# A change to a kernel

A Trainium2 kernel in raw Bass for eight cores. Each change is traced through the code before it is run; then its result is given, and at the end why.

## The inputs

From the reference program:

~~~python
D_MODEL = 1024
BATCH = 32
SEQ = 2048
DEPTH = 1
MIX_WIDTH = D_MODEL
POOL_WIDTH = MIX_WIDTH // 2
POOL_WINDOWS = (2, 4, 8, 16)
POOL_GROUPS = len(POOL_WINDOWS)
POOL_CH = POOL_WIDTH // POOL_GROUPS
SGU_WIDTH = MIX_WIDTH - POOL_WIDTH
SGU_HEADS = 4
SGU_HD = SGU_WIDTH // SGU_HEADS
CHUNK = 128
IN_COLS = POOL_WIDTH + 2 * SGU_WIDTH
D_FF = int(math.ceil((8 * D_MODEL / 3) / 256) * 256)
LN_EPS = 1e-5
DEEPNORM_ALPHA = float((2.0 * DEPTH) ** 0.25)
DEEPNORM_BETA = float((8.0 * DEPTH) ** -0.25)
kernel_name = "hybrid_pool_sgu_deepnorm_layer"
def setup_inputs(seed: int = 0) -> dict:
    key = jax.random.key(seed)
    ks = jax.random.split(key, 16)
    f32 = jnp.float32
    def nrm(k, shape, scale):
        return jax.random.normal(k, shape, f32) * scale
    return {
        "x": jax.random.normal(ks[0], (BATCH, SEQ, D_MODEL), f32),
        "w_in": nrm(ks[1], (DEPTH, D_MODEL, IN_COLS), D_MODEL ** -0.5),
        "pool_w": nrm(ks[2], (DEPTH, POOL_GROUPS, POOL_CH, POOL_CH), POOL_CH ** -0.5),
        "pool_scale": 1.0 + nrm(ks[3], (DEPTH, POOL_WIDTH), 0.1),
        "sgu_ln_g": 1.0 + nrm(ks[4], (DEPTH, SGU_WIDTH), 0.01),
        "sgu_ln_b": nrm(ks[5], (DEPTH, SGU_WIDTH), 0.01),
        "sgu_w": nrm(ks[6], (DEPTH, SGU_HEADS, CHUNK, CHUNK), CHUNK ** -0.5),
        "sgu_b": 1.0 + nrm(ks[7], (DEPTH, SGU_HEADS, CHUNK), 0.01),
        "w_out": nrm(ks[8], (DEPTH, MIX_WIDTH, D_MODEL), MIX_WIDTH ** -0.5 * DEEPNORM_BETA),
        "ln1_g": 1.0 + nrm(ks[9], (DEPTH, D_MODEL), 0.01),
        "ln1_b": nrm(ks[10], (DEPTH, D_MODEL), 0.01),
        "w_gate_up": nrm(ks[11], (DEPTH, D_MODEL, 2 * D_FF), D_MODEL ** -0.5),
        "w_down": nrm(ks[12], (DEPTH, D_FF, D_MODEL), D_FF ** -0.5 * DEEPNORM_BETA),
        "ln2_g": 1.0 + nrm(ks[13], (DEPTH, D_MODEL), 0.01),
        "ln2_b": nrm(ks[14], (DEPTH, D_MODEL), 0.01),
    }
~~~

## The kernel

This version passes the check below. Parts that the changes do not touch are left out, as marked.

~~~python
import numpy as np
from contextlib import ExitStack
import concourse.bass as bass
import concourse.mybir as mybir
from concourse.bass_utils import run_bass_kernel_spmd
F32 = mybir.dt.float32
F16 = mybir.dt.float16
AF = mybir.ActivationFunctionType
ALU = mybir.AluOpType
N_CORES = 8
D = 1024
SEQ = 2048
TOK = 4 * SEQ
T = 1024
NT = TOK // T
DFF = 2816
NJ = DFF // 128
NH = NJ // 2
ALPHA = float(2.0 ** 0.25)
EPS = 1e-5
WINDOWS = (2, 4, 8, 16)
class Once:
    def __init__(self, engine):
        self.engine = engine
        self.seen = {}
    def wait_ge(self, sem, value):
        if self.seen.get(sem.name, 0) < value:
            self.seen[sem.name] = value
            self.engine.wait_ge(sem, value)
SEMAPHORES = (
    "pv pp pu pg pgu pdn po pset "
    "av ap au as1 as2 as4 al1 al2 aq az afold "
    "dws dpw dBsg dbs dba dzv dsc dyl dcw dM dg1 dg2 ds1 da2 dm2 da1 dm1 dT dsum ddn das dnm1 dnm2 "
    "dx1 dy1 dx2 dy2 do dA "
    "qset qhalo qpad qv1 qv2 qa1 qb1 qc1 qa2 qb2 qpr "
    "tr0 tr1 tsmall tsb twoutp twouts tnorm "
    "tx00 tx01 tx1 tw0 tw1 tw2 tw3 tw4 tw5 tsin tsout"
).split()
GATE_HEAD = ((1, 0), (2, 0), (1, 1), (1, 2), (2, 1), (6, 0), (6, 1), (5, 0), (7, 0), (3, 0), (4, 0), (2, 2),
             (5, 1), (7, 1), (6, 2), (3, 1), (4, 1))
GATE_STEP = ((1, 0), (5, 1), (2, 0), (7, 1), (6, 0), (3, 1), (4, 1))
GATE_UP = GATE_HEAD + tuple((p, c - d) for c in range(3, NJ + 1) for p, d in GATE_STEP if c - d < NJ)
GATE_UP_AT = {x: i + 1 for i, x in enumerate(GATE_UP)}
N_GU = len(GATE_UP)
GU_BLOCK = {1: 0, 2: 1, 6: 2, 5: 3, 7: 4, 4: 5, 3: 6}
GU_SIDE = {1: "B11", 2: "B21", 6: "T2", 5: "T1", 7: "T3", 4: "T4", 3: "B22"}
GU_SUM = {5: 1, 7: 2, 6: 3, 3: 4}
HB = {"B11": 0, "B21": 1, "T3": 2, "B22": 3, "T1": 4, "T2": 5, "T4": 6}
XB = (5, 6, 7, 4)
YB = (0, 1, 2, 3)
PLAIN_BANKS = (5, 6, 7, 4, 0, 1, 2, 3)
KPARTS = ((0, 4), (4, 8), (8, 11))
KSPLIT = ((0, 2), (2, 4), (4, 6), (6, 8), (8, 10), (10, 11))
COVER = {0: (0, 1), 1: (1, 2, 3), 2: (3, 4, 5), 3: (5, 6)}
ENDS_ON = {0: 20, 1: 21, 2: 21, 3: 21, 4: 18, 5: 19, 6: 19}
IN_ORDER = (0, 1, 4, 5, 2, 3)
LAST = tuple(("dn", NT - 2, i) for i in range(9)) + tuple(("out", NT - 1, i) for i in range(4)) + tuple(
    ("dn", NT - 2, i) for i in range(9, 21))
LAST_SLOT = (4, 5, 6, 0, 1, 2, 3, 4, 5, 6, 0, 1, 2, 3, 0, 4, 5, 6, 1, 2, 3, 0, 4, 5, 6)
PREP_BUF = (0, 1, 2, 0, 1, 2, 0, 1, 0, 1, 0)
PREP_AT = (3, 5, 7, 9, 11, 13, 15, 17, 19)
def n_prep(q, k):
    return PREP_BUF[:k].count(q)
def n_gu(t, name, j):
    return t * N_GU + GATE_UP_AT[(name, j)]
def n_dn(t, phase, i):
    return (phase * 8 + i + 1) if t == 0 else 96 + 28 * (t - 1) + phase * 4 + i + 1
def n_plain(chunk):
    return 16 * ((1 if chunk % 6 == 5 else 2) + (2 if chunk >= 7 else 0))
def n_dd(t, i):
    return i + 1 if t == 0 else 16 + 28 * (t - 1) + i + 1
def n_q2(t, i):
    return 2 * t + i // 4 + 1 if t + 1 < NT or i < 4 else 2 * t + i - 2
def n_sq1(t, b):
    return 16 * t + b + 1 - (8 if t == NT - 1 else 0)
def n_sq2(t, i):
    return 16 * t + 9 + i + (8 if t == NT - 2 else 0)
def out_at(t, i):
    return (i // 8, i % 8) if t == NT - 1 else ((i // 4) % 2, i // 8 * 4 + i % 4)
def out_bank(t, i):
    return i % 4 if t == NT - 1 else i % 8
def row_slot(t, b):
    return b if b >= 4 or t % 2 == 0 else 8 + b
def chunk_table():
    at, had = {}, [0] * 7
    def put(key, slot):
        had[slot] += 1
        at[key] = (slot, had[slot])
    for t in range(NT):
        if t == NT - 2:
            for key, slot in zip(LAST, LAST_SLOT):
                put(key, slot)
            continue
        n = 21 if t else 12
        if t:
            for i in range(21):
                put(("dn", t, i), (4 + i) % 7)
        if t + 1 < NT:
            for i in range(4):
                put(("out", t + 1, i), (4 + n + i) % 7)
# ... lines 101 to 104 left out
CHUNK = chunk_table()
def build_nc():
    nc = bass.Bass("TRN2", target_bir_lowering=False)
    def din(name, shape):
        return nc.dram_tensor(name, list(shape), F32, kind="ExternalInput").ap()
# ... lines 110 to 127 left out
    w_gu_d = din("w_gate_up", [NJ, 128, 2048])
    w_dn_d = din("w_down", [NH, 128, 4, 512])
    cw_d = din("c_cw", [128, 4, 16])
    out_d = nc.dram_tensor("out", [TOK, D], F32, kind="ExternalOutput").ap()
    scr_gu = nc.dram_tensor("scr_gu", [NJ, 128, 3584], F16, kind="Internal").ap()
    scr_dn = nc.dram_tensor("scr_dn", [7, 128, NH * 512], F16, kind="Internal").ap()
    scr_in = nc.dram_tensor("scr_in", [6, 128, 2048], F16, kind="Internal").ap()
    scr_out = nc.dram_tensor("scr_out", [4, 128, 2048], F16, kind="Internal").ap()
    with ExitStack() as es:
        def sb(name, shape, dt):
            return es.enter_context(nc.sbuf_tensor("sb_" + name, list(shape), dt))
        aR = sb("a", [128, 2 * NJ * 512], F16)
        hT = sb("hT", [128, 7 * 2048], F16)
        H = sb("h", [128, 12, D], F32)
        M = sb("mix", [128, 8, T], F16)
        XS = sb("xs", [128, 8192], F16)
# ... lines 144 to 161 left out
        ps = es.enter_context(nc.psum_tensor("ps", [128, 8, 512], F32))
        S = {n: es.enter_context(nc.semaphore("s_" + n)) for n in SEMAPHORES}
        def several(name, n):
            return [es.enter_context(nc.semaphore(f"s_{name}{i}")) for i in range(n)]
# ... lines 166 to 172 left out
        def fv(region, byte_lo, n):
            return region[:, byte_lo // 2: byte_lo // 2 + 2 * n].bitcast(F32)
        def hv(region, byte_lo, n):
            return region[:, byte_lo // 2: byte_lo // 2 + n]
        def rw(s, lo=0, hi=2048):
            return ring[:, s * 2048 + lo: s * 2048 + hi]
        def rk4(s):
            return rw(s).rearrange("p (k c) -> p k c", k=4)
        def rk8(s):
            return rw(s).rearrange("p (k c) -> p k c", k=8)
# ... lines 183 to 186 left out
        A_HALF = NJ * 1024
        A11, A12, A21, A22 = 0, NH * 1024, A_HALF, A_HALF + NH * 1024
        E1 = 16384
        XP_O, XP_W, Y_O = 12288, 1280, 8192
        U_O, Z_O = A_HALF + 14336, A_HALF + 6144
# ... lines 192 to 199 left out
        def zrow(t, b):
            return hv(M2, b * 2048, D) if t == NT - 1 else z16[b]
        def hrow(t, b):
            return fv(XS, (b - 4) * 4096, D) if t == NT - 1 and b >= 4 else H[:, row_slot(t, b), :]
        def hTv(n, k0=0, k1=4):
            return hT[:, HB[n] * 2048 + k0 * 512: HB[n] * 2048 + k1 * 512]
        def h_side(n):
            return hTv(n).rearrange("p (k t) -> p k t", k=4)
# ... lines 208 to 212 left out
        def col(r, c):
            return st[:, r, c:c + 1]
        def cols(r0, n, c):
            return st[:, r0:r0 + n, c:c + 1]
        def row1(t, b):
            return (t % 2) * 8 + b
# ... lines 219 to 223 left out
        TMP = [tmp(t) for t in range(NT)]
        def a1v(j):
            return hv(aR, j * 1024, 512)
        def a2v(j):
            return hv(aR, A_HALF + j * 1024, 512)
# ... lines 229 to 233 left out
        def mixh(h, half):
            return M[:, 4 + h, half * 512:half * 512 + 512]
        def pe_program(e):
# ... lines 237 to 243 left out
            def in_slot(t, i):
                return 1 + i if t < 2 else CHUNK[("in", t, i)][0]
# ... lines 246 to 295 left out
            def in_stage(t):
                v_stage(t)
                p_stage(t)
                if t == 0:
                    for c in range(2):
                        u_stage(0, c, (2 * c, 2 * c + 1), [("ap", 2 * c + 1 + h) for h in range(2)])
                    setup()
                    u_stage(0, 2, (4, 5), (("afold", 8), ("afold", 1)))
                    u_stage(0, 3, (6, 7), (("afold", 2), ("afold", 3)))
                    return
                for c in range(4):
                    u_stage(t, c, (2 * c, 2 * c + 1), [("ap", 8 * t + 2 * c + 1 + h) for h in range(2)])
# ... lines 308 to 336 left out
            def out_stage(t):
                w.wait_ge(S["dM"], 4 * t + 4)
                for i in range(16):
                    dh, b = out_at(t, i)
                    w.wait_ge(S["dg2"], 8 * t + 4 * (b // 4) + 4)
                    if t == 0:
                        wv = [fold[:, dh * 2048:(dh + 1) * 2048], wouts[:, dh * 2048:(dh + 1) * 2048]]
                        w.wait_ge(S["afold"], 4 * dh + 4)
                        w.wait_ge(S["twouts"], 16)
                    else:
                        wv = []
                        for kh in range(2):
                            s, n = CHUNK[("out", t, dh * 2 + kh)]
                            w.wait_ge(t_chunk[s], 16 * n)
                            wv.append(rw(s))
                    if t == NT - 1 and i >= 4:
                        w.wait_ge(S["do"], 16 * t + i - 3)
                    elif t == NT - 1:
                        w.wait_ge(S["ddn"], n_dd(t - 1, 4 + i))
                    elif i >= 8:
                        w.wait_ge(S["do"], 16 * t + i - 7)
                    elif t == 0:
                        w.wait_ge(S["dg1"], i + 1)
                    elif t == 1:
                        w.wait_ge(S["ddn"], n_dd(0, 8 + (4, 5, 6, 7, 3, 0, 1, 2)[i]))
                    elif i < 4:
                        w.wait_ge(S["ddn"], n_dd(t - 1, 20 + i))
                    else:
                        w.wait_ge(S["ddn"], n_dd(t - 1, 24 + (3, 0, 1, 2)[i - 4]))
                    group(out_bank(t, i), [(M[:, k, b * 128:(b + 1) * 128], wv[k // 4][:, (k % 4) * 512:(k % 4) * 512 + 512])
                                  for k in range(8)]).then_inc(S["po"], 1)
# ... lines 368 to 419 left out
            def gate_up(t):
                k = 0
                for n, (name, j) in enumerate(GATE_UP):
                    product(t, name, j)
                    c = j if name in (1, 2, 6) else j + 1
                    if n >= len(GATE_HEAD) and name in (2, 3) and t + 1 < NT and k < 8:
                        bank = 5 + (7 - k) % 3
                        if k >= 3:
                            w.wait_ge(S["dg1"], 8 * (t + 1) + k - 2)
                        else:
                            w.wait_ge(S["au"], 8 * (t + 2))
                        gate(t + 1, k, bank)
                        k += 1
                    if c == NJ and t:
                        down(t, n - (N_GU - 4))
                    elif c == NJ:
                        plain_down(n - (N_GU - 4))
            def plain_down(n):
                chunk, b = n // 8, n % 8
                dh, k0 = chunk // 6, (chunk % 6) * 2
                k1 = min(k0 + 2, NH)
                s = (4 + chunk) % 7
                bank = PLAIN_BANKS[b]
                w.wait_ge(t_plain[s], n_plain(chunk))
                w.wait_ge(S["dm1" if b < 4 else "dm2"], k1 + NH)
                if chunk == 0:
                    if b < 3:
# ... lines 447 to 456 left out
                for k in range(k0, k1):
                    for x in range(2):
                        f = k + NH * (x if dh == 0 else 1 - x)
                        o = (b // 4) * A_HALF + f * 1024 + (b % 4) * 256
                        pairs.append((hv(aR, o, 128), rv[:, k - k0, x, :]))
                group(bank, pairs, k0 == 0, k1 == NH).then_inc(S["pdn"], 1)
            def down(t, n):
                phase, i = (0, n % 4) if n < 12 else ((n - 8) // 4, n % 4)
                k0, k1 = KPARTS[n // 4] if n < 12 else (0, NH)
                base = t - 1
                bank = (XB if phase in (0, 2, 4, 6) else YB)[i]
                for c in range(k0 // 4, (k1 + 3) // 4):
                    s, had = CHUNK[("dn", t, 3 * phase + c)]
                    w.wait_ge(t_chunk[s], 16 * had)
                if phase == 0:
                    src = hv(aR, A11, NH * 512)
                    w.wait_ge(S["dm1"], NJ * t + k1)
                    if k0 == 0 and i < 3:
                        w.wait_ge(S["dg1"], 8 * min(t + 2, NT))
                    elif k0 == 0:
                        w.wait_ge(S["ds1"], NJ * (t + 1))
                elif phase == 1:
                    src = hv(aR, A12, NH * 512)
                    w.wait_ge(S["dm1"], NJ * (t + 1))
                    w.wait_ge(S["al2"], NJ * (t + 1))
                    w.wait_ge(S["da1"], NJ * (t + 1))
                elif phase == 2:
                    src = hv(aR, A11, NH * 512)
                    w.wait_ge(S["das"], 24 * base + 18)
                    w.wait_ge(S["ddn"], n_dd(t, i))
                elif phase == 3:
                    src = hv(aR, A21, NH * 512)
                    if t + 2 == NT:
                        w.wait_ge(S["do"], 16 * (t + 1) + 13 + i)
                    else:
                        w.wait_ge(S["ddn"], n_dd(t, 4 + i))
                elif phase == 4:
                    src = hv(hT, E1, NH * 512)
                    w.wait_ge(S["ddn"], n_dd(t, 8 + i))
                elif phase == 5:
                    src = hv(aR, A22, NH * 512)
                    w.wait_ge(S["dm2"], NJ * (t + 1))
                    w.wait_ge(S["ddn"], n_dd(t, 12 + i))
                else:
                    src = hv(aR, A12, NH * 512)
                    w.wait_ge(S["das"], 24 * base + 24)
                    w.wait_ge(S["ddn"], n_dd(t, 16 + i))
                pairs = []
                for k in range(k0, k1):
                    s = CHUNK[("dn", t, 3 * phase + k // 4)][0]
                    pairs.append((src[:, k * 512 + i * 128: k * 512 + i * 128 + 128], rk4(s)[:, k % 4, :]))
                ins = group(bank, pairs, k0 == 0 and phase in (0, 1, 3), k1 == NH)
                if k1 == NH:
                    ins.then_inc(S["pdn"], 1)
            in_stage(0)
# ... lines 512 to 596 left out
            def gate_up(t):
                copy1(t, 0)
                copy1(t, 1)
                silu1(t, 0)
                silu1(t, 1)
                copy2(t, 0)
                copy2(t, 1)
                copy4(t, 0)
                copy1(t, 2)
                silu2(t, 0)
                silu1(t, 2)
                copy4(t, 1)
                copy2(t, 2)
                silu2(t, 1)
                for c in range(3, NJ + 1):
                    if c < NJ:
                        copy1(t, c)
                    copy4(t, c - 1)
                    if c < NJ:
                        silu1(t, c)
                        copy2(t, c)
                    silu2(t, c - 1)
                    if t == NT - 1 and c < 7:
                        square2(t - 1, c + 1)
            def in_stage(t):
                p = t - 1
                for b in range(8):
                    gelu_v(t, b)
                    if t and b >= 3:
                        normalise(p, b)
                for q in range(8):
                    copy_p(t, q)
                if t == 0:
                    for q in range(4):
                        gelu_u(0, q, q)
                    for i in range(8):
                        w.wait_ge(S["pset"], i + 2)
                        w.wait_ge(S["dzv"], 8)
                        e.activation(out=fold[:, i * 512:(i + 1) * 512], in_=ps[:, (5 + i) % 8, :],
                                     func=AF.Copy).then_inc(S["afold"], 1)
                    for q in range(4, 8):
                        gelu_u(0, q, q)
                    return
                for q in range(8):
                    gelu_u(t, q, q)
            def out_stage(t):
                if t:
                    for i in range(4, 8):
                        square2(t - 1, i)
                for b in range(4):
                    square1(t, b)
                for b in range(3):
                    normalise(t, b)
                for b in range(4, 8):
                    square1(t, b)
# ... lines 652 to 672 left out
        def dve_program(e):
            w = Once(e)
            def tt(out, in0, in1, op):
                return e.tensor_tensor(out=out, in0=in0, in1=in1, op=op)
# ... lines 677 to 692 left out
            def v_normal(t, b):
                w.wait_ge(S["qv2"], 4 * t + b // 2 + 1)
                e.tensor_scalar(out=zv[:, b, :], in0=gv[b % 4], scalar1=stv[:, b, 6:7], scalar2=stv[:, b, 9:10],
                                op0=ALU.subtract, op1=ALU.mult).then_inc(S["dzv"], 1)
            def pool_scan(t, g):
                odd, win = t % 2, WINDOWS[g]
                w.wait_ge(S["ap"], 8 * t + 2 * g + 2)
                w.wait_ge(S["qpad"], 4 * t + g + 1)
                w.wait_ge(S["dM"], 4 * t + g)
                if odd:
                    w.wait_ge(S["dyl"], 4 * (t // 2) + g + 1)
                e.tensor_tensor_scan(out=yv, data0=xp[:, g, 16:1040], data1=xp[:, g, 16 - win:1040 - win],
                                     initial=ylast[:, g:g + 1] if odd else 0.0, op0=ALU.add,
                                     op1=ALU.subtract).then_inc(S["dsc"], 1)
                w.wait_ge(S["dsc"], 4 * t + g + 1)
                if not odd:
                    e.tensor_copy(out=ylast[:, g:g + 1], in_=yv[:, T - 1:T]).then_inc(S["dyl"], 1)
                    w.wait_ge(S["tsmall"], 16 * 9)
                    tt(yv[:, 0:16], yv[:, 0:16], cw[:, g, :], ALU.mult).then_inc(S["dcw"], 1)
            def pool_mix(t, g):
                if t % 2 == 0:
                    w.wait_ge(S["dcw"], 4 * (t // 2) + g + 1)
                e.scalar_tensor_tensor(out=M[:, g, :], in0=xp[:, g, 16:1040], scalar=-float(WINDOWS[g]), in1=yv,
                                       op0=ALU.mult, op1=ALU.add).then_inc(S["dM"], 1)
# ... lines 717 to 734 left out
            def mean2(t, i):
                b = (4, 5, 6, 7, 0, 1, 2, 3)[i]
                if t == 0:
                    w.wait_ge(S["ddn"], 16)
                elif b >= 4:
                    w.wait_ge(S["ddn"], n_dd(t, 20 + b - 4))
                else:
                    w.wait_ge(S["ddn"], n_dd(t, 24 + b))
                e.tensor_scalar(out=col(16 + b, 2), in0=col(16 + b, 0), scalar1=col(16 + b, 1), scalar2=-1.0 / D,
                                op0=ALU.add, op1=ALU.mult).then_inc(S["dnm2"], 1)
# ... lines 745 to 756 left out
            def gain2(t, i):
                b = (4, 5, 6, 7, 0, 1, 2, 3)[i]
                hb = hrow(t, b)
                w.wait_ge(S["tnorm"], 16 * 4)
                w.wait_ge(S["aq"], n_sq2(t, i))
                e.scalar_tensor_tensor(out=hb, in0=hb, scalar=col(16 + b, 2), in1=g2B[:], op0=ALU.add,
                                       op1=ALU.mult).then_inc(S["dx2"], 1)
            def shift2(t, i):
                b = (4, 5, 6, 7, 0, 1, 2, 3)[i]
                hb = hrow(t, b)
                w.wait_ge(S["tnorm"], 16 * 4)
                w.wait_ge(S["qb2"], n_q2(t, i))
                w.wait_ge(S["dx2"], 8 * t + i + 1)
                e.scalar_tensor_tensor(out=hb, in0=hb, scalar=col(16 + b, 5), in1=b2B[:], op0=ALU.mult,
                                       op1=ALU.add).then_inc(S["dy2"], 1)
            def out_row(t, i):
# ... lines 773 to 778 left out
                e.scalar_tensor_tensor(out=hh, in0=hh, scalar=ALPHA, in1=ps[:, out_bank(t, i), :], op0=ALU.mult, op1=ALU.add,
                                       accum_out=st[:, rr, dh:dh + 1]).then_inc(S["do"], 1)
            def affine(t, half):
                w.wait_ge(S["tsmall"], 16 * 9)
                w.wait_ge(S["tr%d" % half], 64 * (t + 1))
                for k in range(8):
                    v = hTv((("B11", "T3"), ("B21", "B22"))[k // 4][half], k % 4, k % 4 + 1)
                    e.tensor_scalar(out=v, in0=v, scalar1=g1T[:, k:k + 1], scalar2=b1T[:, k:k + 1], op0=ALU.mult,
                                    op1=ALU.add).then_inc(S["dA"], 1)
            def operand_sums(t, lo, hi):
                for n in range(lo, hi):
                    out, in0, in1, a, needs = (("T1", "T3", "B11", 0, 0), ("T2", "B22", "T1", 0, 1),
                                               ("T1", "T3", "B11", 2, 0), ("T2", "B22", "T1", 2, 3),
                                               ("T3", "B22", "T3", 0, 1), ("T4", "B21", "T2", 0, 2),
                                               ("T3", "B22", "T3", 2, 3), ("T4", "B21", "T2", 2, 4))[n]
                    w.wait_ge(S["dA"], 16 * t + 16)
                    if needs:
                        w.wait_ge(S["dT"], 8 * t + needs)
                    tt(hTv(out, a, a + 2), hTv(in0, a, a + 2), hTv(in1, a, a + 2),
                       ALU.subtract).then_inc(S["dT"], 1)
# ... lines 799 to 802 left out
                tt(gblk(j, 3), gblk(j, 6), gblk(j, 5), ALU.add).then_inc(S["dsum"], 1)
                tt(gblk(j, 4), gblk(j, 0), gblk(j, 6), ALU.subtract).then_inc(S["dsum"], 1)
                w.wait_ge(S["dsum"], n + 1)
                tt(gblk(j, 2), gblk(j, 3), gblk(j, 0), ALU.subtract).then_inc(S["dsum"], 1)
                w.wait_ge(S["dsum"], n + 3)
                tt(gblk(j, 6), gblk(j, 1), gblk(j, 2), ALU.subtract).then_inc(S["dsum"], 1)
            def add1(t, j):
                w.wait_ge(S["as1"], NJ * t + j + 1)
                w.wait_ge(S["pgu"], n_gu(t, 2, j))
                tt(TMP[t][0][j % 2], ps[:, 4, :], TMP[t][0][j % 2], ALU.add).then_inc(S["ds1"], 1)
            def add2(t, j):
                w.wait_ge(S["as4"], NJ * t + j + 1)
                w.wait_ge(S["pgu"], n_gu(t, 7, j))
                tt(a2v(j), ps[:, 3, :], TMP[t][2][j % 2], ALU.add).then_inc(S["da2"], 1)
            def times2(t, j):
                w.wait_ge(S["da2"], NJ * t + j + 1)
                w.wait_ge(S["al2"], NJ * t + j + 1)
                tt(a2v(j), a2v(j), TMP[t][4][j % 2], ALU.mult).then_inc(S["dm2"], 1)
            def add_and_times1(t, j):
                w.wait_ge(S["as2"], NJ * t + j + 1)
                w.wait_ge(S["pgu"], n_gu(t, 4, j))
                if j == 0 and t + 1 < NT:
                    w.wait_ge(S["qhalo"], 4 * ((t + 1) // 2 + 1))
                if t == 1 and j == 15:
                    w.wait_ge(t_preps[2], 16 * n_prep(2, NH))
                tt(a1v(j), ps[:, 3, :], TMP[t][1][j % 2], ALU.add).then_inc(S["da1"], 1)
                w.wait_ge(S["da1"], NJ * t + j + 1)
                w.wait_ge(S["al1"], NJ * t + j + 1)
                tt(a1v(j), a1v(j), TMP[t][3][j % 2], ALU.mult).then_inc(S["dm1"], 1)
            def aside(t, c, part):
                if t == 0 and part == 0 and 3 <= c < NJ - 1:
                    weight_sums(c + 1)
                if t + 1 < NT and 3 <= c < 7:
                    gate(t + 1, 2 * (c - 3) + part, 5 + (7 - 2 * (c - 3) - part) % 3)
                elif t + 1 == NT and part == 0 and 3 <= c < 15:
                    if c < 7:
                        shift2(t - 1, c - 3)
                    else:
                        (gain2 if c < 11 else shift2)(t - 1, 4 + (c - 7) % 4)
                elif t > 1 and part == 0 and 7 <= c < 11:
                    shift2(t - 1, c - 3)
                elif part and t and 7 <= c < 23:
                    (gain1 if (c - 7) % 2 == 0 else shift1)(t, (c - 7) // 2)
            def gate_up(t):
                if t == 0:
                    weight_sums(0)
                    weight_sums(1)
                add1(t, 0)
                add1(t, 1)
                if t == 0:
                    weight_sums(2)
                add2(t, 0)
                times2(t, 0)
                add_and_times1(t, 0)
                add1(t, 2)
                add2(t, 1)
                if t == 0:
                    weight_sums(3)
                times2(t, 1)
                add_and_times1(t, 1)
                for c in range(3, NJ + 1):
                    aside(t, c, 0)
                    if c < NJ:
                        add1(t, c)
                    add2(t, c - 1)
                    aside(t, c, 1)
                    times2(t, c - 1)
                    add_and_times1(t, c - 1)
            def down_row(t, phase, i):
                b, dh, first, last, bank = ((i, 0, 1, 0, XB), (i, 0, 0, 1, YB), (4 + i, 0, 1, 0, XB), (4 + i, 1, 1, 0, YB),
                                            (4 + i, 1, 0, 1, XB), (4 + i, 0, 0, 1, YB), (i, 1, 1, 1, XB))[phase]
                hh = hrow(t, b)[:, dh * 512:(dh + 1) * 512]
                w.wait_ge(S["dy1"], 8 * t + b + 1)
                w.wait_ge(S["pdn"], n_dn(t, phase, i))
                if not first:
                    w.wait_ge(S["ddn"], n_dd(t, 4 * (phase - 1) + i if phase < 5 else 8 + i))
                ins = e.scalar_tensor_tensor(out=hh, in0=hh, scalar=ALPHA if first else 1.0, in1=ps[:, bank[i], :],
                                             op0=ALU.mult, op1=ALU.add,
                                             **({"accum_out": st[:, 16 + b, dh:dh + 1]} if last else {}))
                ins.then_inc(S["ddn"], 1)
# ... lines 883 to 891 left out
                def v(region, o):
                    return hv(region, o + f0 * 1024, (f1 - f0) * 512)
# ... lines 894 to 910 left out
            def down(t):
# ... lines 912 to 919 left out
                        mean2(0, i)
                    for i in range(4):
                        gain2(0, i)
                    return
                for which in range(2):
                    for n in range(6):
                        act_sum(t, which, n)
                for i in range(4):
                    down_row(t, 0, i)
                for n in range(3):
                    act_sum(t, 2, n)
                down_row(t, 1, 0)
                for n in range(3, 6):
                    act_sum(t, 2, n)
                for i in range(1, 4):
                    down_row(t, 1, i)
                for i in range(4):
                    act_sum(t, 3, i)
                    down_row(t, 2, i)
                if t == NT - 2:
                    for n in range(4, 6):
                        act_sum(t, 3, n)
                    for i in range(16):
                        out_row(t + 1, i)
                        if i >= 8:
                            mean1(t + 1, i - 8)
                    for i in range(4):
                        down_row(t, 3, i)
                else:
                    for i in range(2):
                        act_sum(t, 3, 4 + i)
                        down_row(t, 3, i)
                    for i in range(2, 4):
                        down_row(t, 3, i)
                for phase in range(4, 6):
                    for i in range(4):
                        down_row(t, phase, i)
                        if phase == 5:
                            mean2(t, i)
                for i in range(4):
                    gain2(t, i)
                    down_row(t, 6, i)
                if t == NT - 2:
                    for i in range(4, 8):
                        mean2(t, i)
                    for half in range(2):
                        affine(t + 1, half)
                    operand_sums(t + 1, 0, 8)
            def out_stage(t):
                if t:
                    for i in range(4, 8):
                        mean2(t - 1, i)
                for i in range(16):
                    out_row(t, i)
                    if t and i < 4:
                        shift2(t - 1, i)
                    elif t and i in (5, 7, 9, 11):
                        gain2(t - 1, 4 + (i - 5) // 2)
                    if i >= 12:
                        mean1(t, i - 8)
                    elif 4 <= i < 8:
                        mean1(t, i - 4)
            def in_stage(t):
                for b in range(8):
                    v_stats(t, b)
                    if b % 2 == 1 and b > 1:
                        v_normal(t, b - 3)
                        v_normal(t, b - 2)
                    if t == 2 and b in (5, 7):
                        shift2(0, 4 + (b - 5) // 2)
                v_normal(t, 6)
                v_normal(t, 7)
                for i in range(6, 8):
                    if t == 2:
                        shift2(0, i)
                for g in range(4):
                    if t and g < 2:
                        affine(t - 1, g)
                        if g:
                            operand_sums(t - 1, 0, 8)
                    pool_scan(t, g)
                    pool_mix(t, g)
                    if t == 0 and g == 0:
                        setup_early()
                    if t == 0 and g == 1:
                        setup_bias()
            in_stage(0)
            for k in range(8):
                gate(0, k, k)
            out_stage(0)
            in_stage(1)
            for t in range(NT):
                gate_up(t)
                down(t)
                if t + 1 == NT:
                    for i in range(4):
                        shift2(t, i)
                    for i in range(4, 8):
                        mean2(t, i)
                    for i in range(4, 8):
                        gain2(t, i)
                        shift2(t, i)
                    break
                if t + 2 < NT:
                    out_stage(t + 1)
                    in_stage(t + 2)
        def pool_program(e):
            w = Once(e)
            e.memset(nhalf[:], -0.5).then_inc(S["qset"], 1)
            def v_rstd(t, p):
                def c(i):
                    return stv[:, 2 * p:2 * p + 2, i:i + 1]
                w.wait_ge(S["dba"], 8 * t + 2 * p + 2)
                e.tensor_scalar(out=c(8), in0=c(7), scalar1=1.0, scalar2=EPS, op0=ALU.mult,
                                op1=ALU.add).then_inc(S["qv1"], 1)
# ... lines 1035 to 1049 left out
            def norm2(t, i, n):
                r = 16 + (4, 5, 6, 7, 0, 1, 2, 3)[i]
                done = n_q2(t, i + n - 1)
                w.wait_ge(S["aq"], n_sq2(t, i + n - 1))
                e.tensor_scalar(out=cols(r, n, 4), in0=cols(r, n, 3), scalar1=1.0 / D, scalar2=EPS, op0=ALU.mult,
                                op1=ALU.add).then_inc(S["qa2"], 1)
                w.wait_ge(S["qa2"], done)
                e.tensor_tensor(out=cols(r, n, 5), in0=cols(r, n, 4),
                                in1=nhalf[:, 0:n].rearrange("p (n o) -> p n o", o=1), op=ALU.pow).then_inc(S["qb2"], 1)
            def pads(t, g):
                w.wait_ge(S["pp"], 8 * t + 2 * g + 1)
                if t % 2:
                    w.wait_ge(S["qhalo"], 4 * (t // 2) + g + 1)
                    e.tensor_copy(out=xp[:, g, 0:16], in_=halo[:, g, :]).then_inc(S["qpad"], 1)
                else:
                    e.memset(xp[:, g, 0:16], 0.0).then_inc(S["qpad"], 1)
                    w.wait_ge(S["ap"], 8 * t + 2 * g + 2)
                    e.tensor_copy(out=halo[:, g, :], in_=xp[:, g, 1024:1040]).then_inc(S["qhalo"], 1)
            def in_stage(t):
                for p in range(4):
                    v_rstd(t, p)
                for g in range(4):
                    pads(t, g)
            def load_x(t, half):
                if t > 1:
                    if t == 2:
                        w.wait_ge(S["pdn"], 8 * (4 + 4 * half) + 1)
                    else:
                        w.wait_ge(S["pdn"], n_dn(t - 2, 2 + 2 * half, 0))
                    w.wait_ge(S["dm1"], NJ * (t - 1))
                    w.wait_ge(S["dm2"], NJ * (t - 1))
                else:
                    w.wait_ge(S["pu"], 8)
                e.dma_start(out=XS[:, half * 4096:(half + 1) * 4096], in_=xT_d[t, half]).then_inc(t_x[half], 16)
            def load_prep(k):
                q = PREP_BUF[k]
                if k < 2:
                    w.wait_ge(t_store[2 * q], 16)
                    w.wait_ge(t_store[2 * q + 1], 16)
                elif k == 2:
                    w.wait_ge(S["dM"], 4 * 3)
                else:
                    w.wait_ge(t_preps[q], 16 * n_prep(q, k))
                e.dma_start(out=prep_v(q, 0, 4), in_=w_dn_d[k].rearrange("p b c -> p (b c)")).then_inc(t_prep[q], 16)
            def sums_prep(k):
                q = PREP_BUF[k]
                w.wait_ge(t_prep[q], 16 * n_prep(q, k + 1))
                for o, (out, in0, in1) in enumerate(((4, 3, 0), (5, 2, 4), (3, 2, 3), (6, 1, 5))):
                    if o:
                        w.wait_ge(S["qpr"], 4 * k + o)
                    e.tensor_tensor(out=prep_v(q, out), in0=prep_v(q, in0), in1=prep_v(q, in1),
                                    op=ALU.subtract).then_inc(S["qpr"], 1)
            e.dma_start(out=rw(1), in_=w_in_d[0]).then_inc(S["tw0"], 16)
            e.dma_start(out=XS[:, 0:2048], in_=xT_d[0, 0, :, 0:2048]).then_inc(S["tx00"], 16)
            e.dma_start(out=rw(2), in_=w_in_d[1]).then_inc(S["tw1"], 16)
            e.dma_start(out=XS[:, 2048:4096], in_=xT_d[0, 0, :, 2048:4096]).then_inc(S["tx01"], 16)
            w.wait_ge(S["tw0"], 16)
            e.dma_start(out=XS[:, 4096:8192], in_=xT_d[0, 1]).then_inc(S["tx1"], 16)
            e.dma_start(out=rw(3), in_=w_in_d[4]).then_inc(S["tw4"], 16)
            w.wait_ge(S["tw1"], 16)
            e.dma_start(out=rw(4), in_=w_in_d[5]).then_inc(S["tw5"], 16)
            w.wait_ge(S["tx00"], 16)
            w.wait_ge(S["tx01"], 16)
            e.dma_start(out=rw(5), in_=w_in_d[2]).then_inc(S["tw2"], 16)
            e.dma_start(out=rw(6), in_=w_in_d[3]).then_inc(S["tw3"], 16)
            e.dma_start(out=sb16, in_=sbB_d).then_inc(S["tsb"], 16)
            e.dma_start(out=woutp.rearrange("p (g c) -> p g c", g=4), in_=w_outp_d).then_inc(S["twoutp"], 16)
            w.wait_ge(S["pv"], 1)
            e.dma_start(out=wouts.rearrange("p (d h c) -> p d h c", d=2, h=4), in_=w_outs_d).then_inc(S["twouts"], 16)
            in_stage(0)
            load_x(1, 0)
            load_x(1, 1)
            norm1(0, 0)
            norm1(0, 1)
            in_stage(1)
            for j in range(NJ):
                s = j % 4
                if j >= 4:
                    w.wait_ge(S["pgu"], n_gu(0, 4, j - 4))
# ... lines 1129 to 1138 left out
            for chunk in range(12):
                dh, k0 = chunk // 6, (chunk % 6) * 2
                k1 = min(k0 + 2, NH)
                s = (4 + chunk) % 7
                if chunk < 7:
                    w.wait_ge(S["pgu"], n_gu(0, 4, ENDS_ON[s]))
                    if s == 5:
                        w.wait_ge(S["pgu"], n_gu(0, 4, 18))
                    for u in range(4):
                        if s in COVER[u]:
                            for q in range(2):
                                w.wait_ge(t_gus[u][q], 16 * (6 if u < 2 else 5))
                else:
                    w.wait_ge(S["pdn"], 8 * (chunk - 7) + 8)
                rv = rw(s, 0, (k1 - k0) * 1024).rearrange("p (k b c) -> p k b c", k=k1 - k0, b=2)
                for k in range(k0, k1):
                    e.dma_start(out=rv[:, k - k0, :, :], in_=w_dn_d[k, :, 2 * dh:2 * dh + 2, :]).then_inc(t_plain[s], 16)
                if chunk == 11:
                    load_x(2, 0)
                    load_x(2, 1)
            for t in range(NT):
                if t:
                    if t + 2 < NT:
                        load_x(t + 2, 0)
                        load_x(t + 2, 1)
                if t == NT - 2:
                    norm1(t + 1, 0)
                    norm1(t + 1, 1)
                norm2(t, 0, 4)
                if t + 1 == NT:
                    for i in range(4, 8):
                        norm2(t, i, 1)
                    break
                norm2(t, 4, 4)
                if t + 2 < NT:
                    norm1(t + 1, 0)
                    norm1(t + 1, 1)
                if t + 2 < NT:
                    in_stage(t + 2)
                if t == 0:
                    for k in range(3):
                        load_prep(k)
                    for k in range(NH):
                        sums_prep(k)
                        if k < 5:
                            load_prep(k + 3)
                        elif 6 <= k < NH - 2:
                            load_prep(k + 2)
        def sp_program(e):
            w = Once(e)
            def transposes(t):
                for b in range(8):
                    w.wait_ge(S["az"], 8 * t + b + 1)
                    o = HB["B11" if b < 4 else "T3"] * 2048
                    v = hT[:, o:o + 4096].rearrange("p (k t) -> p k t", k=8)
                    e.dma_start_transpose(out=v[:, :, (b % 4) * 128:(b % 4) * 128 + 128],
                                          in_=zrow(t, b)).then_inc(S["tr%d" % (b // 4)], 16)
            def load_rows(t, b):
                s = row_slot(t, b)
                if t == 0:
                    w.wait_ge(S["pp"], b + 1)
                elif t == NT - 1 and b >= 4:
                    w.wait_ge(S["dm1"], NJ * t)
                    w.wait_ge(S["dm2"], NJ * t)
                elif b >= 4:
                    w.wait_ge(t_store[s], 16 * t)
                elif t == 1:
                    w.wait_ge(S["po"], 16)
                    w.wait_ge(S["tsout"], 16 * 4)
                else:
                    w.wait_ge(t_store[s], 16 * (t // 2))
                    if t == 2:
                        w.wait_ge(t_preps[0], 16 * n_prep(0, NH))
                        w.wait_ge(t_preps[1], 16 * n_prep(1, NH))
                r0 = t * T + b * 128
                e.dma_start(out=hrow(t, b), in_=x_d[r0:r0 + 128, :]).then_inc(t_row[s], 16)
            def store_rows(t, i):
                b = (4, 5, 6, 7, 0, 1, 2, 3)[i]
                s, r0 = row_slot(t, b), t * T + b * 128
                w.wait_ge(S["dy2"], 8 * t + i + 1)
                e.dma_start(out=out_d[r0:r0 + 128, :], in_=hrow(t, b)).then_inc(t_store[s], 16)
            def load_gate_up(t, j):
                s = j % 4
                if j >= 4:
                    w.wait_ge(S["pgu"], n_gu(t, 4, j - 4))
                elif t + 1 == NT:
                    w.wait_ge(S["pdn"], n_dn(t - 1, 5 if s < 2 else 6, 3))
# ... lines 1226 to 1235 left out
            def store_gate_up(j):
                s = j % 4
                for q, i, n in ((0, 0, 3), (1, 3, 4)):
                    w.wait_ge(S["dsum"], j * 4 + 3 + q)
                    e.dma_start(out=scr_gu[j, :, i * 512:(i + n) * 512], in_=gblk(j, i, n)).then_inc(t_gus[s][q], 16)
            def store_prep(k):
                q = PREP_BUF[k]
                w.wait_ge(S["qpr"], 4 * k + 4)
                e.dma_start(out=scr_dn[:, :, k * 512:(k + 1) * 512].rearrange("i p c -> p i c"),
                            in_=prep_v(q, 0, 7).rearrange("p (i c) -> p i c", i=7)).then_inc(t_preps[q], 16)
            def released(key):
# ... lines 1247 to 1250 left out
                else:
                    w.wait_ge(S["po"], 16 * t + 8 * (n // 2) + 8)
            def load_down(t, n):
                s = CHUNK[("dn", t, n)][0]
                phase, c = n // 3, n % 3
                if t == NT - 2 and n >= 7:
                    released(("dn", t, n))
                elif n < 7:
                    w.wait_ge(S["pgu"], n_gu(t, 4, ENDS_ON[s]))
                else:
                    w.wait_ge(S["pdn"], n_dn(t, (n - 7) // 3, 3))
                k0, k1 = KPARTS[c]
                if t == 1:
                    for q in range(3):
                        w.wait_ge(t_preps[q], 16 * n_prep(q, k1))
                e.dma_start(out=rw(s, 0, (k1 - k0) * 512),
                            in_=scr_dn[(0, 1, 5, 3, 4, 6, 2)[phase], :, k0 * 512:k1 * 512]).then_inc(t_chunk[s], 16)
            def load_out(t, n):
                s = CHUNK[("out", t, n)][0]
# ... lines 1270 to 1279 left out
                if n >= 3:
                    w.wait_ge(S["po"], 16 * (t - 1) + (12, 12, 16)[n - 3])
                elif t == 2:
                    w.wait_ge(S["pdn"], 8 * (9 + n) + 8)
                else:
                    w.wait_ge(S["pdn"], n_dn(t - 2, 6, 3))
                w.wait_ge(S["tsin"], 16 * 6)
                e.dma_start(out=rw(s), in_=scr_in[IN_ORDER[n]]).then_inc(t_chunk[s], 16)
            w.wait_ge(S["tw0"], 16)
            for dst, src in ((sgT[:], sgT_d), (scaleT[:], scaleT_d), (cw[:], cw_d), (g1T[:], g1T_d), (b1T[:], b1T_d),
                             (sguw32.rearrange("p (h t) -> p h t", h=4), sguwT_d),
                             (mask32.rearrange("p (h t) -> p h t", h=4), maskT_d),
                             (bs32.rearrange("p (h t) -> p h t", h=4), bsB_d),
                             (pw32.rearrange("p (g c) -> p g c", g=4), poolwT_d)):
                e.dma_start(out=dst, in_=src).then_inc(S["tsmall"], 16)
            for b in range(8):
                load_rows(0, b)
            for i, c in ((4, 2), (6, 3), (8, 0), (10, 1), (12, 4), (14, 5)):
                w.wait_ge(S["po"], i + 1)
                if i == 10:
                    for n in range(2):
                        w.wait_ge(S["afold"], 4)
                        e.dma_start(out=scr_out[n], in_=(fold, wouts)[n][:, 0:2048]).then_inc(S["tsout"], 16)
                e.dma_start(out=scr_in[c], in_=rw(1 + IN_ORDER.index(c))).then_inc(S["tsin"], 16)
            w.wait_ge(S["afold"], 8)
            for n in range(2, 4):
                e.dma_start(out=scr_out[n], in_=(fold, wouts)[n % 2][:, 2048:4096]).then_inc(S["tsout"], 16)
            w.wait_ge(S["pv"], 10)
            for dst, src in ((g1B, g1B_d), (b1B, b1B_d), (g2B, g2B_d), (b2B, b2B_d)):
                e.dma_start(out=dst[:], in_=src).then_inc(S["tnorm"], 16)
            transposes(0)
            for t in range(NT):
                for j in range(NJ):
                    if t:
                        load_gate_up(t, j)
                    if t == 0:
                        store_gate_up(j)
                    if t == 0 and 8 <= j < 12:
                        load_rows(1, j - 8)
                    elif 1 < t < NT - 1 and 15 <= j < 19:
                        load_rows(t + 1, j - 15)
                    if t + 1 == NT and (7 <= j < 11 or 14 <= j < 18):
                        store_rows(t - 1, j - 7 if j < 11 else j - 10)
                    elif t > 1 and t + 1 < NT and 11 <= j < 15:
                        store_rows(t - 1, j - 7)
                    elif t == 1 and j < 4:
                        store_rows(0, 4 + j)
                    if t == 1:
                        for k in range(9):
                            if PREP_AT[k] == j:
                                store_prep(k)
                if t == 1:
                    store_prep(9)
                    load_down(1, 0)
                    load_down(1, 1)
                    store_prep(10)
                    for n in range(2, 4):
                        load_down(1, n)
                    for b in range(4):
                        load_rows(2, b)
                if t == NT - 2:
                    for n, (name, u, chunk) in enumerate(LAST):
                        if n == 7:
                            for b in range(4, 8):
                                load_rows(t + 1, b)
                        (load_down if name == "dn" else load_out)(u, chunk)
                    transposes(t + 1)
                    continue
                if t:
                    for n in range(4 if t == 1 else 0, 21):
                        load_down(t, n)
                if t + 1 == NT:
                    break
                for n in range(4):
                    load_out(t + 1, n)
                for i in range(4):
                    store_rows(t, i)
                if t + 2 < NT:
                    for n in range(3):
                        load_in(t + 2, n)
                for b in range(4, 8):
                    load_rows(t + 1, b)
                if t + 2 < NT:
                    for n in range(3, 6):
                        load_in(t + 2, n)
                    transposes(t + 1)
            for i in range(8):
                store_rows(NT - 1, i)
            for s in range(12):
                w.wait_ge(t_store[s], 16 * (NT if 4 <= s < 8 else NT // 2))
        with nc.Block() as block:
            @block.sync
            def _(e):
                sp_program(e)
            @block.scalar
            def _(e):
                act_program(e)
            @block.vector
            def _(e):
                dve_program(e)
            @block.gpsimd
            def _(e):
                pool_program(e)
            @block.tensor
            def _(e):
                pe_program(e)
# ... lines 1386 to 1396 left out
def _bcast(v, n=128):
    v = np.asarray(v, dtype=np.float32).reshape(1, -1)
    return np.ascontiguousarray(np.broadcast_to(v, (n, v.shape[1])))
_NC_CACHE = {}
def kernel(x, w_in, pool_w, pool_scale, sgu_ln_g, sgu_ln_b, sgu_w, sgu_b,
# ... lines 1402 to 1413 left out
    wg = np.stack([wg[:, :, 0, 0], wg[:, :, 0, 1], wg[:, :, 1, 1], wg[:, :, 1, 0]], axis=2)
    wd = f(w_down)[0].reshape(2, NH, 128, 2, 512).transpose(1, 2, 0, 3, 4)
    wd = np.stack([wd[:, :, 0, 0], wd[:, :, 1, 0], wd[:, :, 1, 1], wd[:, :, 0, 1]], axis=2)
    shared = {
# ... lines 1418 to 1444 left out
~~~

## The check

Each version is built for the chip and then run in the instruction-level simulator with its race detector on. The run must end, and the outputs must be finite and agree with the reference within bounds. A version can fail by a data race, a semaphore race, a deadlock, NaN or inf, wrong values, a read of memory that it has not written, or a refusal by the build. The simulator fills memory that was never written with NaN and refuses most reads of bytes that still belong to an earlier tile.

## Change 1, to the kernel above

~~~diff
--- before.py
+++ after.py
@@ -57,8 +57,8 @@
 LAST = tuple(("dn", NT - 2, i) for i in range(9)) + tuple(("out", NT - 1, i) for i in range(4)) + tuple(
     ("dn", NT - 2, i) for i in range(9, 21))
 LAST_SLOT = (4, 5, 6, 0, 1, 2, 3, 4, 5, 6, 0, 1, 2, 3, 0, 4, 5, 6, 1, 2, 3, 0, 4, 5, 6)
-PREP_BUF = (0, 1, 2, 0, 1, 2, 0, 1, 0, 1, 0)
-PREP_AT = (3, 5, 7, 9, 11, 13, 15, 17, 19)
+PREP_BUF = (0, 1, 0, 1, 0, 1, 2, 0, 1, 2, 0)
+PREP_AT = (3, 5, 6, 8, 10, 11, 13, 14, 16, 18, 20)
 def n_prep(q, k):
     return PREP_BUF[:k].count(q)
 def n_gu(t, name, j):
@@ -839,8 +839,12 @@
                         shift2(t - 1, c - 3)
                     else:
                         (gain2 if c < 11 else shift2)(t - 1, 4 + (c - 7) % 4)
-                elif t > 1 and part == 0 and 7 <= c < 11:
-                    shift2(t - 1, c - 3)
+                elif t + 1 < NT and part == 0 and c == 7:
+                    pool_scan(t + 1, 3)
+                elif t + 1 < NT and part == 0 and c == 8:
+                    pool_mix(t + 1, 3)
+                elif t > 1 and part == 0 and 9 <= c < 13:
+                    shift2(t - 1, c - 5)
                 elif part and t and 7 <= c < 23:
                     (gain1 if (c - 7) % 2 == 0 else shift1)(t, (c - 7) // 2)
             def gate_up(t):
@@ -956,15 +960,17 @@
                         down_row(t, phase, i)
                         if phase == 5:
                             mean2(t, i)
+                    if t == NT - 2 and phase == 4:
+                        affine(t + 1, 0)
+                        affine(t + 1, 1)
+                    elif t == NT - 2:
+                        operand_sums(t + 1, 0, 8)
                 for i in range(4):
                     gain2(t, i)
                     down_row(t, 6, i)
                 if t == NT - 2:
                     for i in range(4, 8):
                         mean2(t, i)
-                    for half in range(2):
-                        affine(t + 1, half)
-                    operand_sums(t + 1, 0, 8)
             def out_stage(t):
                 if t:
                     for i in range(4, 8):
@@ -992,7 +998,7 @@
                 for i in range(6, 8):
                     if t == 2:
                         shift2(0, i)
-                for g in range(4):
+                for g in range(3 if t else 4):
                     if t and g < 2:
                         affine(t - 1, g)
                         if g:
@@ -1086,7 +1092,7 @@
                 if k < 2:
                     w.wait_ge(t_store[2 * q], 16)
                     w.wait_ge(t_store[2 * q + 1], 16)
-                elif k == 2:
+                elif n_prep(q, k) == 0:
                     w.wait_ge(S["dM"], 4 * 3)
                 else:
                     w.wait_ge(t_preps[q], 16 * n_prep(q, k))
@@ -1176,14 +1182,12 @@
                 if t + 2 < NT:
                     in_stage(t + 2)
                 if t == 0:
-                    for k in range(3):
-                        load_prep(k)
+                    load_prep(0)
+                    load_prep(1)
                     for k in range(NH):
                         sums_prep(k)
-                        if k < 5:
-                            load_prep(k + 3)
-                        elif 6 <= k < NH - 2:
-                            load_prep(k + 2)
+                        for n in ((2,), (3,), (4,), (5,), (6, 7), (8,), (9,), (10,), (), (), ())[k]:
+                            load_prep(n)
         def sp_program(e):
             w = Once(e)
             def transposes(t):
@@ -1316,24 +1320,20 @@
                         store_gate_up(j)
                     if t == 0 and 8 <= j < 12:
                         load_rows(1, j - 8)
-                    elif 1 < t < NT - 1 and 15 <= j < 19:
-                        load_rows(t + 1, j - 15)
+                    elif 1 < t < NT - 1 and 17 <= j < 21:
+                        load_rows(t + 1, j - 17)
                     if t + 1 == NT and (7 <= j < 11 or 14 <= j < 18):
                         store_rows(t - 1, j - 7 if j < 11 else j - 10)
-                    elif t > 1 and t + 1 < NT and 11 <= j < 15:
-                        store_rows(t - 1, j - 7)
+                    elif t > 1 and t + 1 < NT and 13 <= j < 17:
+                        store_rows(t - 1, j - 9)
                     elif t == 1 and j < 4:
                         store_rows(0, 4 + j)
                     if t == 1:
-                        for k in range(9):
+                        for k in range(NH):
                             if PREP_AT[k] == j:
                                 store_prep(k)
                 if t == 1:
-                    store_prep(9)
-                    load_down(1, 0)
-                    load_down(1, 1)
-                    store_prep(10)
-                    for n in range(2, 4):
+                    for n in range(4):
                         load_down(1, n)
                     for b in range(4):
                         load_rows(2, b)
@@ -1342,8 +1342,9 @@
                         if n == 7:
                             for b in range(4, 8):
                                 load_rows(t + 1, b)
+                        elif n == 20:
+                            transposes(t + 1)
                         (load_down if name == "dn" else load_out)(u, chunk)
-                    transposes(t + 1)
                     continue
                 if t:
                     for n in range(4 if t == 1 else 0, 21):
~~~

### Trace

**Step 1. Hunks in order.**
- a: `PREP_BUF`, `PREP_AT`: which of three buffers holds prep k, and at which j of tile 1 it is stored.
- b: `aside`: `pool_scan(t+1,3)` at c=7, `pool_mix(t+1,3)` at c=8; `shift2(t-1,·)` moves to c=9..12. Touches `xp`, `yv`, `M[:,3]`, `dsc`, `dM`.
- c: `down(NT-2)`: `affine(7)` after phase 4, `operand_sums(7)` after phase 5. Touches `hT`, `dA`, `dT`.
- d: DVE `in_stage`: `range(3 if t else 4)`.
- e: `load_prep`: the first use of buffer 2 waits on `dM`.
- f: Pool: new prep load order.
- g: SP: row stores at j=13..16, row loads at 17..20, all prep stores inside the j loop.
- h: SP: `transposes(7)` before LAST entry 20.

**Step 2. Count of `dM` (b, d).** Tile 0 gives 4. `in_stage(1)` gives 5, 6, 7, and `gate_up(0)` c=8 gives 8. `pool_scan(1,3)` waits for `dM` 4+3=7, `ap` 16, `qpad` 8 and `dyl` 4. All come from in-stages that precede `gate_up(0)` on their engines. Middle trip: `in_stage(2)` starts with `pool_scan(2,0)` waiting for 8, met by the moved mix. Last: `gate_up(6)` c=8 gives 32, which PE `out_stage(7)` awaits through `4 * t + 4`. Tile 7's `gate_up` has t+1=NT, so nothing is scanned twice. Each tile has four scans in order.

**Step 3. Does the late scan overwrite live activations?** `XP_O` 12288 plus 4·1280 fp16 elements (10240 bytes) ends at 22528 = `A_HALF`. Together with the `qhalo` wait in `add_and_times1`, this places `xp` in the first half of `aR`, and `yv` (4096 bytes at 8192) on `a1v(8..11)`; the view lines themselves are left out. `xp` group 3 starts at 19968, in `a1v(19)`. At c=7 the DVE has written `a1v(0..5)`; at the mix, c=8, `a1v(0..6)`. `a1v(8)` is written at c=9. Between mix and that write stands `times2(t,7)`, which waits for `da2` from `add2(t,7)`, issued after the mix. `a1v(19)` comes at c=20. The scan also waits for its own `dsc` before `yv` is read, and an even tile's mix waits for `dcw`. No overwrite.

**Step 4. `M[:,3]`.** Its old reader is PE `out_stage(t)`; DVE `out_stage(t)` consumes all sixteen groups before `gate_up(t)`. Its next reader awaits `dM`. Closed.

**Step 5. Prep buffers 0 and 1.** Buffer 0 holds k=0,2,4,7,10; buffer 1 holds 1,3,5,8; buffer 2 holds 6,9. `load_prep(0)` and `(1)` wait for stores of rows 0..3, issued at j=0..3. `store_prep(0)` at j=3 follows `store_rows(0,7)` in the body, so `load_prep(1)` is not blocked. After sums 0, `load_prep(2)` waits for `t_preps[0]` 16, from the store at j=3. After sums 4, `load_prep(7)` waits for 48: the stores of 0, 2 and 4 at j=3, 6, 10. `load_prep(10)` after sums 7 waits for 64, the last at j=14. `load_prep(8)` waits for `t_preps[1]` 48, the last at j=11. Every awaited store needs only sums already done on Pool, and a buffer has one load or store in flight, so no count can be met by another transfer.

**Step 6. Buffer 2.** `load_prep(6)` has `n_prep(2,6)`=0 and waits for `dM` 12, now reached at `gate_up(1)` c=8. Until then Pool is held. The DVE needs nothing from Pool past `in_stage(2)` and `norm1(1)`, both earlier. SP up to j=10 needs sums 0..4 only, done before that wait. No cycle here.

The end is the harder side: DVE at j=15 (c=16) waits for `t_preps[2]` 32, and `store_prep(9)` is at SP j=18. SP must pass `load_gate_up(1,18)`, waiting for `n_gu(1,4,14)`. `add_and_times1(1,14)` at c=15 already waited for that product, so it is complete before the DVE stops. `store_prep(8)` at j=16 needs sums 8, whose load awaits j=11. `load_prep(9)` awaits the store of 6 at j=13, then sums 9 follow. SP reaches j=18 and frees the DVE.

With `dM` 12 the DVE has also passed `qhalo` 8 at j=0, so Pool's halo copy precedes the DMA. `prep_v` is partly left out; the j=15 guard agrees with seven 1024-byte blocks on `a1v(15..21)`.

**Step 7. Readers of scratch.** `load_down(1,n)` waits for `n_prep(q,k1)`: k1=4 gives 2,2,0; k1=8 gives 4,3,1; k1=11 gives 5,4,2. These match stores of k<k1. `load_rows(2,0..3)` wait for 80 and 64. Closed.

**Step 8. Row timing.** For t=2..6, `shift2(t-1,4..7)` at c=9..12 meets stores at j=13..16. SP at j=13 has already issued weights through 13; the DVE at c=9 needs fewer. Row loads at 17..20 follow those stores and still wait on `t_store`: tile 3 waits for 16 on slots 8..11, tile 4 for 32 on 0..3. Ordered.

**Step 9. Transposes before LAST[20].** LAST[20] is dn16 in slot 3, whose previous holder is LAST[13], dn9, of phase 3. Entries 13..19 (dn9..dn15) reuse slots held by dn6..dn8 and the out chunks, so they need phase 2 and `out_stage(7)` only. Phases 3 and 4 (dn9..dn14) thus have their weights. The transposes wait for `az` 64. Could that depend on phase 5, whose dn16 is queued behind them? `n_sq1(7,b)`=105+b and `n_sq2(6,0)`=113 put all of `square1(7)` first, and Pool runs `norm1(7,·)` before `norm2(6,0,4)`. Neither needs phase 5. Whether ACT places `normalise(7,·)` before `square2(6,0..3)` lies in left-out lines; if after, the `mean2` rows of phase 5 would close a cycle. No printed line shows that order.

**Step 10. Bytes of the moved transposes and affine.** They fill `hT` 0..16384. Phase 4 reads `E1`=16384 through 27648; no overlap. `gate_up(6)` on PE precedes `out_stage(7)`, and `az` 64 follows the latter's results, so its reads of `hT` are over. Sources are `M2` rows, normalised after `out_stage(7)`. Only SP issues transposes, so the Trainium skill's DMA rule that two transposing streams corrupt each other is not touched. `affine` waits for `tr0` and `tr1` 512.

**Step 11. `operand_sums(7)` after phase 5.** It writes T1, T2, T4 (phase 4's source) and T3. Phase 4's `down_row` calls waited for `pdn` n_dn(6,4,3), so PE has finished reading. Phases 5 and 6 read `A22` and `A12`. `dA` 128 and the `dT` steps are unchanged. `act_sum` calls all precede on the DVE. Closed.

**Step 12. Weighing.** No fault follows from printed lines. The riskiest new access is buffer 2's DMA over `xp`, closed by `w.wait_ge(S["dM"], 4 * 3)`, with the j=15 wait on the other side. The remaining doubt is the unseen ACT order of step 9, which would be a deadlock. The forecast is a pass.

Verdict before the run: it passes the check (chance of passing: 82 in 100).

### Result

The version passed the check.

## Why change 1 passed

A near version deadlocked:

~~~text
DeadlockException: Deadlock detected!
simulate(): machine quiescent with 5 timeline(s) still parked — deadlock:
  Core 0: PE waits for SP, SP waits for PL, PL waits for DVE, DVE waits for PE.
  Core 0: PE is stuck at I-13854 (EventSemaphore, just before kernel.py:241): s_gu0_0 (Sem191) is 16 and must be >= 32. SP I-290 (DMACopy, kernel.py:1241) would add 16, but comes 4 instructions after I-286, where SP is stuck; 40 more instructions would add to it.
[cut]
~~~

From that version to this one:

~~~diff
--- before.py
+++ after.py
@@ -58,6 +58,6 @@
     ("dn", NT - 2, i) for i in range(9, 21))
 LAST_SLOT = (4, 5, 6, 0, 1, 2, 3, 4, 5, 6, 0, 1, 2, 3, 0, 4, 5, 6, 1, 2, 3, 0, 4, 5, 6)
-PREP_BUF = (0, 1, 2, 0, 1, 2, 0, 1, 0, 1, 0)
-PREP_AT = (3, 5, 7, 9, 11, 13, 15, 17, 19)
+PREP_BUF = (0, 1, 0, 1, 0, 1, 2, 0, 1, 2, 0)
+PREP_AT = (3, 5, 6, 8, 10, 11, 13, 14, 16, 18, 20)
 def n_prep(q, k):
     return PREP_BUF[:k].count(q)
@@ -1093,5 +1093,5 @@
                     w.wait_ge(t_store[2 * q], 16)
                     w.wait_ge(t_store[2 * q + 1], 16)
-                elif k == 2:
+                elif n_prep(q, k) == 0:
                     w.wait_ge(S["dM"], 4 * 3)
                 else:
@@ -1183,12 +1183,10 @@
                     in_stage(t + 2)
                 if t == 0:
-                    for k in range(3):
-                        load_prep(k)
+                    load_prep(0)
+                    load_prep(1)
                     for k in range(NH):
                         sums_prep(k)
-                        if k < 5:
-                            load_prep(k + 3)
-                        elif 6 <= k < NH - 2:
-                            load_prep(k + 2)
+                        for n in ((2,), (3,), (4,), (5,), (6, 7), (8,), (9,), (10,), (), (), ())[k]:
+                            load_prep(n)
         def sp_program(e):
             w = Once(e)
@@ -1332,13 +1330,9 @@
                         store_rows(0, 4 + j)
                     if t == 1:
-                        for k in range(9):
+                        for k in range(NH):
                             if PREP_AT[k] == j:
                                 store_prep(k)
                 if t == 1:
-                    store_prep(9)
-                    load_down(1, 0)
-                    load_down(1, 1)
-                    store_prep(10)
-                    for n in range(2, 4):
+                    for n in range(4):
                         load_down(1, n)
                     for b in range(4):
~~~

The riskiest spot is Pool's first use of prep buffer 2, which waits `w.wait_ge(S["dM"], 4 * 3)`. The twelfth `dM` is `pool_mix(2,3)`. In the kernel before the change it ran in DVE `in_stage(2)`, before `gate_up(1)`; both versions with the moved mix reach it only at c=8 of `gate_up(1)`.

The near version kept buffer 2 at k=2, and all three loads preceded `sums_prep(0)`. Pool therefore waited for the DVE with no sums done. `store_prep(0)` at j=3 needs `qpr` 4, so SP likely stopped there (I-286), short of the weights for j=4. PE lacked them: `s_gu0_0 (Sem191) is 16 and must be >= 32`. The DVE waited for PE and never reached c=8. The four legs match the message; it does not print which semaphores SP, Pool and the DVE wait on.

Here buffer 2 is first used at k=6, and `((2,), (3,), (4,), (5,), (6, 7), ...)` issues that load after `sums_prep(4)`. Stores 0 to 4, at j=3, 5, 6, 8 and 10, need only those sums, and c=8 needs weights up to j=7. SP keeps feeding PE until the mix runs.

The rule comes from the code: each engine runs its program in order, so a wait holds everything behind it.

On a chip. No chip run of this version is shown, and a pass in the simulator leaves that open.

The trace in hindsight. Step 6 decided it: `load_prep(6)` waits for `dM` 12, but sums 0..4 are done before it, which is exactly what the near version lacked. Step 5's semaphore counts support it. Step 9 left open whether ACT puts `normalise(7,·)` before the late `square2(6,·)`; that order is in left-out lines, and the result shows that no deadlock arises there. Steps 3 and 6 place `yv` and buffer 2 from omitted views, a guess that the run is consistent with.

To carry over. When a producer is moved later in one engine's program, find every wait on its count on other engines and check that the work queued behind that wait is not needed to reach the producer's new place.
